# A change to a kernel

A Trainium2 kernel in Tile for eight cores. Each change is traced through the code before it is run; then its result is given, and at the end why.

## The inputs

From the reference program:

~~~python
D_MODEL = 1024
BATCH = 1
SEQ = 1024
DEPTH = 1
MEM_LEN = 256
NORM_EPS = 1e-5
D_FF = 2816
SSD_WIDTH = D_MODEL // 2
DIFF_WIDTH = D_MODEL - SSD_WIDTH
SSD_HEAD_DIM = 64
SSD_HEADS = SSD_WIDTH // SSD_HEAD_DIM
SSD_GROUPS = 2
SSD_STATE = 128
SSD_CONV = 5
SSD_CHUNK = 128
SSD_CONV_DIM = SSD_WIDTH + 2 * SSD_GROUPS * SSD_STATE
DIFF_HEADS = 4
DIFF_HEAD_DIM = DIFF_WIDTH // (2 * DIFF_HEADS)
DIFF_V_DIM = 2 * DIFF_HEAD_DIM
ROPE_THETA = 500000.0
ROPE_DIM = DIFF_HEAD_DIM // 4
Q_BLOCK = 128
XATTN_HEADS = 4
XATTN_HEAD_DIM = D_MODEL // XATTN_HEADS
IN_SSD = SSD_WIDTH + SSD_CONV_DIM + 2 * SSD_HEADS
IN_DIFF = 3 * DIFF_WIDTH
D_IN_PROJ = IN_SSD + IN_DIFF
kernel_name = "hybrid_ssd_diffattn_macaron_encoder"
~~~

The reference program's inputs, by name, type and shape, before any split over the cores:

~~~text
x: bfloat16 [1, 1024, 1024]
mem: bfloat16 [1, 256, 1024]
ffn1_norm_g: bfloat16 [1, 1024]
ffn1_w_gate: bfloat16 [1, 1024, 2816]
ffn1_w_up: bfloat16 [1, 1024, 2816]
ffn1_w_down: bfloat16 [1, 2816, 1024]
mix_norm_g: bfloat16 [1, 1024]
w_in: bfloat16 [1, 1024, 3088]
conv_w: bfloat16 [1, 5, 1024]
conv_b: bfloat16 [1, 1024]
dt_bias_fwd: bfloat16 [1, 8]
dt_bias_bwd: bfloat16 [1, 8]
A_log_fwd: bfloat16 [1, 8]
A_log_bwd: bfloat16 [1, 8]
D_skip: bfloat16 [1, 8]
ssd_norm_g: bfloat16 [1, 512]
lambda_q1: bfloat16 [1, 64]
lambda_k1: bfloat16 [1, 64]
lambda_q2: bfloat16 [1, 64]
lambda_k2: bfloat16 [1, 64]
diff_subln_g: bfloat16 [1, 128]
w_out: bfloat16 [1, 1024, 1024]
xattn_norm_g: bfloat16 [1, 1024]
mem_norm_g: bfloat16 [1, 1024]
xattn_w_q: bfloat16 [1, 1024, 1024]
xattn_w_kv: bfloat16 [1, 1024, 2048]
xattn_w_o: bfloat16 [1, 1024, 1024]
ffn2_norm_g: bfloat16 [1, 1024]
ffn2_w_gate: bfloat16 [1, 1024, 2816]
ffn2_w_up: bfloat16 [1, 1024, 2816]
ffn2_w_down: bfloat16 [1, 2816, 1024]
final_norm_g: bfloat16 [1024]
~~~

## The kernel

This version passes the check below. Parts that the changes do not touch are left out, as marked.

~~~python
import math
import numpy as np
import ml_dtypes
import concourse.bass as bass
import concourse.tile as tile
from concourse import libnrt, mybir
BF = mybir.dt.bfloat16
F32 = mybir.dt.float32
HF = mybir.dt.float16
AF = mybir.ActivationFunctionType
OP = mybir.AluOpType
AX = mybir.AxisListType
GROUPS = [list(range(8))]
EPS = 1e-5
DBG = None
def input_shard_spec():
    pair = ("core_a", "core_b")
    return {
        "x": (None, pair, None),
        "ffn1_w_gate": (None, None, "hbm"),
        "ffn1_w_up": (None, None, "hbm"),
        "ffn1_w_down": (None, "hbm", None),
        "ffn2_w_gate": (None, None, "hbm"),
        "ffn2_w_up": (None, None, "hbm"),
        "ffn2_w_down": (None, "hbm", None),
        "xattn_w_q": (None, "hbm", pair),
        "xattn_w_o": (None, pair, "hbm"),
    }
def _bf(a):
    return np.asarray(a, dtype=np.float32).astype(ml_dtypes.bfloat16)
def _tables():
    i = np.arange(128)
    row, col = i[:, None], i[None, :]
    mats = [row == col, row <= col, row >= col, row > col, row < col]
    for k in (0, 1, 3, 4):
        mats.append(0.5 * (row == col + k - 2))
    mats.append((row % 16) == col)
    cb = np.concatenate([m.astype(np.float32) for m in mats], axis=1)
    inv = 1.0 / (500000.0 ** (np.arange(0, 16, 2, dtype=np.float32) / np.float32(16)))
    ang = np.arange(1024, dtype=np.float32)[:, None] * inv[None, :].astype(np.float32)
    c, s = np.cos(ang), np.sin(ang)
    rope = np.concatenate([c, c, -s, s], axis=1).astype(np.float32)
    halo = np.zeros((8, 33, 2, 128), np.float32)
    halo[:, 32, 0, :] = 1
    for r in range(8):
        if r > 0:
            halo[r, 2 * (r - 1), 0, 0] = 1
            halo[r, 2 * (r - 1) + 1, 0, 1] = 1
            halo[r, 2 * (r - 1) + 1, 1, 0] = 1
        if r < 7:
            halo[r, 16 + 2 * (r + 1), 0, 127] = 1
            halo[r, 16 + 2 * (r + 1), 1, 126] = 1
            halo[r, 16 + 2 * (r + 1) + 1, 1, 127] = 1
    e = np.arange(8)
    cc = np.zeros((128, 16 + 16 + 256 + 16), np.float32)
    cp = i // 16
    cc[:, 0:8] = cp[:, None] < e[None, :]
    cc[:, 8:16] = cp[:, None] > e[None, :]
    cc[:, 16:32] = (i % 16)[:, None] == np.arange(16)[None, :]
    cc[0:8, 32:160] = e[:, None] > cp[None, :]
    cc[0:8, 160:288] = e[:, None] < cp[None, :]
    cc[0:8, 288:296] = e[:, None] < e[None, :]
    cc[0:8, 296:304] = e[:, None] > e[None, :]
    return cb, rope, halo, cc
def kernel(tc, ins, outs):
    nc = tc.nc
    V, A, P, T, S = nc.vector, nc.scalar, nc.gpsimd, nc.tensor, nc.sync
    cb_np, rope_np, halo_np, cc_np = _tables()
    cb_d = nc.inline_tensor(cb_np.astype(np.float16), name="cb_tab")
    rope_d = nc.inline_tensor(rope_np, name="rope_tab")
    halo_d = nc.inline_tensor((0.5 * halo_np).reshape(264, 256).astype(np.float16), name="halo_tab")
    cc_d = nc.inline_tensor(cc_np, name="cc_tab")
    pid = nc.sync.partition_id()
    par = pid % 2
    hx = pid // 2
    import contextlib
    es = contextlib.ExitStack()
    with es:
        cst = es.enter_context(tc.tile_pool(name="cst", bufs=1))
        wdp = es.enter_context(tc.tile_pool(name="wdp", bufs=1))
        ring = es.enter_context(tc.tile_pool(name="ring", bufs=6))
        t4p = es.enter_context(tc.tile_pool(name="t4p", bufs=1))
        xfp = es.enter_context(tc.tile_pool(name="xfp", bufs=2))
        t2p = es.enter_context(tc.tile_pool(name="t2p", bufs=10))
        t10p = es.enter_context(tc.tile_pool(name="t10p", bufs=1))
        smp = es.enter_context(tc.tile_pool(name="smp", bufs=16))
        dgp = es.enter_context(tc.tile_pool(name="dgp", bufs=5))
        pp1 = es.enter_context(tc.psum_pool(name="pp1", bufs=4))
        pp2 = es.enter_context(tc.psum_pool(name="pp2", bufs=2))
        def t2(shape, dt=HF, name="t2"):
            return t2p.tile(shape, dt, name=name, tag="t2")
        def sm(w, name="sm"):
            return smp.tile([128, w], F32, name=name, tag="sm")
        def p1(shape, dt=F32, name="p1"):
            return pp1.tile(shape, dt, name=name, tag="p1")
        def p2(shape, dt=F32, name="p2"):
            return pp2.tile(shape, dt, name=name, tag="p2")
        kv_all = cst.tile([128, 8, 1024], HF, name="kv_all")
        m_all = cst.tile([128, 8, 1024], HF, name="m_all")
        n_all = cst.tile([128, 8, 1024], HF, name="n_all")
        part1 = cst.tile([128, 1024], HF, name="part1")
        halo = cst.tile([33, 2, 1024], HF, name="halo")
        sx = cst.tile([128, 1024], HF, name="sx")
        prev = cst.tile([128, 1024], HF, name="prev")
        tots = cst.tile([8, 16], F32, name="tots")
        part2 = part1
        loads = []
        SYNC = mybir.DependencyInfo(mybir.DependencyClass.Sync, mybir.DependencyReason.DATA)
        def after(inst, dep):
            tc.add_manual_dep(inst.ins, dep.ins.name, SYNC, reason="load order")
        def ld(out, in_, gate=None, lag=4):
            d = S.dma_start(out=out, in_=in_)
            if len(loads) >= lag:
                after(d, loads[-lag])
            if gate is not None:
                after(d, gate)
            loads.append(d)
            return d
        cb = cst.tile([128, 10, 128], HF, name="cb")
        x_own = t2([128, 1024], BF, "x_own")
        x_par = t2([128, 1024], BF, "x_par")
        grow1 = cst.tile([8, 128], BF, name="grow1")
        gu_s = [ins[f"ffn1_w_{k}"][0].rearrange("(t p) f -> p t f", p=128) for k in ("gate", "up")]
        gu0 = ring.tile([128, 8, 2, 256], BF, name="gu", tag="ring")
        ld(gu0[:, 0:4, 0, :], gu_s[0][:, 0:4, 0:256])
        S.dma_start(out=x_own[:], in_=ins["x"][0, bass.ds(par * 128, 128), :])
        S.dma_start(out=x_par[:], in_=ins["x"][0, bass.ds(128 - par * 128, 128), :])
        A.dma_start(out=cb[:, 0, :], in_=cb_d[:, 0:128])
        convr = n_all[0:1, 0:5, :].bitcast(BF)
        A.dma_start(out=convr, in_=ins["conv_w"][0:1, :, :])
        A.dma_start(out=halo[32:33, 0, :].bitcast(BF), in_=ins["conv_b"][:, :])
        A.dma_start(out=grow1[:], in_=ins["ffn1_norm_g"][0].rearrange("(r p) -> r p", p=128))
        ident = cb[:, 0, :]
        Tle, Tge, Ggt, Glt = (cb[:, i, :] for i in (1, 2, 3, 4))
        ones = cst.tile([128, 128], HF, name="ones")
        V.memset(ones[:], 1.0)
        mhalf = cst.tile([128, 4], F32, name="mhalf")
        V.memset(mhalf[:], -0.5)
        rmul = cst.tile([128, 3], F32, name="rmul")
        for i, v in enumerate((32.0, 4.0, 16.0)):
            V.memset(rmul[:, i:i + 1], v)
        dummy = cst.tile([128, 4], F32, name="dummy")
        A.activation(out=dummy[:, 0:1], in_=mhalf[:, 0:1], func=AF.Silu)
        identb = cst.tile([128, 128], BF, name="identb")
        V.tensor_copy(out=identb[:], in_=ident)
        convw = cst.tile([128, 5, 1024], BF, name="convw")
        P.partition_broadcast(convw[:], convr)
        V.memset(halo[32:33, 1, :], 0.0)
        A.activation(out=halo[32:33, 0, :], in_=halo[32:33, 0, :].bitcast(BF), func=AF.Copy)
        gcol = cst.tile([128, 45], F32, name="gcol")
        gps1 = p1([128, 8], BF, name="gps1")
        T.transpose(gps1[:], grow1[:], identb[0:8, 0:8])
        V.tensor_copy(out=gcol[:, 0:8], in_=gps1[:])
        ET = mybir.EngineType
        msched = contextlib.ExitStack()
        msched.enter_context(tc.manual_schedule(engines={ET.PE, ET.DVE, ET.Activation, ET.Pool}))
        def rstd_of(ssq, n, w, name="rstd"):
            r = sm(w, name)
            V.tensor_scalar(out=r[:], in0=ssq, scalar1=n * EPS, scalar2=None, op0=OP.add)
            P.tensor_tensor(out=r[:], in0=r[:], in1=mhalf[:, 0:w], op=OP.pow)
            return r
        def diag_of(r, mul, name="diag"):
            d = dgp.tile([128, 128], HF, name=name, tag="diag")
            V.tensor_scalar(out=d[:], in0=ident, scalar1=r, scalar2=mul, op0=OP.mult, op1=OP.mult)
            return d
        def sumsq(src):
            acc = sm(2, "acc")
            junk = t2([128, 1024], BF, "junk")
            A.activation(out=junk[:, 0:512], in_=src[:, 0:512], func=AF.Square, accum_out=acc[:, 0:1])
            V.scalar_tensor_tensor(out=junk[:, 512:1024], in0=src[:, 512:1024], scalar=1.0, in1=src[:, 512:1024],
                                   op0=OP.mult, op1=OP.mult, accum_out=acc[:, 1:2])
            r = sm(1, "rstd")
            V.scalar_tensor_tensor(out=r[:], in0=acc[:, 0:1], scalar=1024 * EPS, in1=acc[:, 1:2], op0=OP.add, op1=OP.add)
            P.tensor_tensor(out=r[:], in0=r[:], in1=mhalf[:, 0:1], op=OP.pow)
            return r
        hs2 = [slice(0, 512), slice(512, 1024)]
        def fold_half(xb, goff, dst, j):
            ps = p1([128, 4, 128], HF, name="nT")
            for b in range(4):
                kt = 4 * j + b
                T.transpose(ps[:, b, :], xb[:, kt * 128:(kt + 1) * 128], ident)
            V.tensor_tensor(out=dst[:, 4 * j:4 * j + 4, :], in0=ps[:],
                            in1=gcol[:, goff + 4 * j:goff + 4 * j + 4].unsqueeze(2).broadcast_to([128, 4, 128]), op=OP.mult)
        def fold_sq(xb, acc, j):
            junk = t2([128, 512], BF, "junk")
            A.activation(out=junk[:], in_=xb[:, hs2[j]], func=AF.Square, accum_out=acc[:, j:j + 1])
        def fold_rs(acc):
            r = sm(1, "rstd")
            V.scalar_tensor_tensor(out=r[:], in0=acc[:, 0:1], scalar=1024 * EPS, in1=acc[:, 1:2], op0=OP.add, op1=OP.add)
            P.tensor_tensor(out=r[:], in0=r[:], in1=mhalf[:, 0:1], op=OP.pow)
            rs = sm(3, "rs3")
            P.tensor_tensor(out=rs[:], in0=r[:, 0:1].broadcast_to([128, 3]), in1=rmul[:], op=OP.mult)
            return rs
        def send_to(cc, dst_of, src, sem_of, target_of, gather=None):
            for arm in tc.SwitchCoreId([mybir.EngineType.Pool], n=128):
                r = arm.logical % 8
                base = arm.logical - r
                dp = libnrt.logical_to_physical_core_id(base + target_of(r), 0)
                if gather is None or r != 0:
                    pa = libnrt.PhysicalAddress.from_phys(dp, node_id=0)
                    mask = libnrt.get_dma_mask_from_physical(int(arm) % 128, dp)
                    cc.remote_dma(dst_of(r), src, remote_sem=sem_of(r), pid=pa.pnc, routing_id=pa.rid, dma_engine_mask=mask)
                else:
                    for q in range(1, 8):
                        n = bin(libnrt.get_dma_mask_from_physical(libnrt.logical_to_physical_core_id(base + q, 0), dp)).count("1")
                        cc.wait_inc(sem_of(q), n, acquire=[gather(q)])
        def load_gu(nm, c):
            a = c * 256
            w = 128 if c == 5 else 256
            t = gu0 if nm == "ffn1" and c == 0 else ring.tile([128, 8, 2, 256], BF, name="gu", tag="ring")
            for i, k in enumerate(("gate", "up")):
                src = ins[f"{nm}_w_{k}"][0].rearrange("(t p) f -> p t f", p=128)
                for q in range(2):
                    if nm == "ffn1" and c + i + q == 0:
                        continue
                    ld(t[:, 4 * q:4 * q + 4, i, 0:w], src[:, 4 * q:4 * q + 4, a:a + w], lag=8 if nm == "ffn1" else 4)
            return t
        def load_wd(nm, wd, gate=None):
            src = ins[f"{nm}_w_down"][0].rearrange("(t p) m -> p t m", p=128)
            for a in range(0, 11, 2):
                b = min(a + 2, 11)
                ld(wd[:, a:b, :], src[:, a:b, :], gate=gate, lag=8 if nm == "ffn1" else 4)
        rsb = cst.tile([128, 2, 128], HF, name="rsb")
        def row_of(r):
            ps = p1([128, 128], name="row")
            T.matmul(ps[:], ones[:], diag_of(r, 32.0)[:], start=True, stop=True)
            return ps
        def ffn(gu, wd, cc, sems, part, xres, fin, early, mid_at, hook=lambda k: None, mid=lambda: None, half=None):
            act = t10p.tile([128, 11, 256], HF, name="act", tag="t10")
            prev_ft = []
            def mm(ps, ft, a, b, lo=0, hi=8):
                w = gu[ft // 2]
                o = (ft % 2) * 128
                for i in range(2):
                    for kt in range(lo, hi):
                        T.matmul(ps[:, i, a * 128:b * 128], w[:, kt, i, o:o + 128], hT[:, a:b, kt, :], start=kt == 0, stop=kt == 7)
            def product():
                if prev_ft:
                    ft, sg, gus = prev_ft.pop()
                    V.tensor_tensor(out=act[:, ft, :], in0=sg[:], in1=gus[:, 1, :], op=OP.mult)
            def finish(ps, ft):
                gus = t2([128, 2, 256], HF, "gus")
                V.tensor_tensor(out=gus[:], in0=ps[:], in1=rsb[:].rearrange("p a b -> p (a b)").unsqueeze(1).broadcast_to([128, 2, 256]), op=OP.mult)
                sg = t2([128, 256], HF, "sg")
                A.activation(out=sg[:], in_=gus[:, 0, :], func=AF.Silu)
                product()
                prev_ft.append((ft, sg, gus))
                hook(ft)
            first = []
            if half is not None:
                for lo in (0, 4):
                    for ft in range(early):
                        if lo == 0:
                            first.append(p2([128, 2, 512], name="gups")[:, :, 0:256])
                        mm(first[ft], ft, 0, 1, lo, lo + 4)
                    if lo == 0:
                        half()
                mid()
            for ft in range(early if half is None else 0):
                ps = p1([128, 2, 256], name="gups")
                mm(ps, ft, 0, 1)
                first.append(ps)
                if ft == mid_at and half is None:
                    mid()
            for ft in range(early):
                mm(first[ft], ft, 1, 2)
                if ft + 100 == mid_at:
                    mid()
                finish(first[ft], ft)
            for ft in range(early, 11):
                ps = p1([128, 2, 256], name="gups")
                mm(ps, ft, 0, 2)
                finish(ps, ft)
            product()
            def down(tk, hf, mid=None):
                h = hs2[hf]
                ps = p1([128, 512], name="down")
                for ft in range(11):
                    if ft == 5 and mid is not None:
                        mid()
                    T.matmul(ps[:], act[:, ft, tk * 128:(tk + 1) * 128], wd[:, ft, h], start=ft == 0, stop=ft == 10)
                return ps
            snd = t2([128, 1024], HF, "snd")
            hook("pre")
            for hf in range(2):
                h = hs2[hf]
                ps = down(1, hf)
                A.activation(out=snd[:, h], in_=ps[:], func=AF.Copy, scale=0.5)
                send_to(cc, lambda r: part[:, h], snd[:, h], lambda r: sems[hf], lambda r: r ^ 1)
                cc.wait_inc(sems[hf], 16, acquire=[part[:, h]])
            xr = xfp.tile([128, 1024], F32, name="xr", tag="xf")
            def xadd(hf):
                V.tensor_tensor(out=xr[:, hs2[hf]], in0=xres[:, hs2[hf]], in1=part[:, hs2[hf]], op=OP.add)
            fin(lambda hf, mid=None: down(0, hf, mid), xadd, xr)
        hT = cst.tile([128, 2, 8, 128], HF, name="hT")
        gb = lambda o, n: gcol[:, o:o + n].unsqueeze(2).broadcast_to([128, n, 128])
        xps = []
        for i, xt in enumerate((x_own, x_par)):
            for j in range(2):
                ps = p1([128, 4, 128], BF, name="xT")
                for b in range(4):
                    kt = 4 * j + b
                    T.transpose(ps[:, b, :], xt[:, kt * 128:(kt + 1) * 128], identb[:])
                xps.append(ps)
        for q in (0, 2, 3):
            V.tensor_tensor(out=hT[:, q // 2, 4 * (q % 2):4 * (q % 2) + 4, :], in0=xps[q][:], in1=gb(4 * (q % 2), 4), op=OP.mult)
        for b in range(4):
            A.activation(out=hT[:, 0, 4 + b, :], in_=xps[1][:, b, :], func=AF.Copy, scale=gcol[:, 4 + b:5 + b])
        acc4 = sm(4, "acc4")
        r2 = sm(2, "r2")
        for i, xt in enumerate((x_own, x_par)):
            junk = t2([128, 1024], BF, "junk")
            A.activation(out=junk[:, 0:512], in_=xt[:, 0:512], func=AF.Square, accum_out=acc4[:, i:i + 1])
            V.scalar_tensor_tensor(out=junk[:, 512:1024], in0=xt[:, 512:1024], scalar=1.0, in1=xt[:, 512:1024],
                                   op0=OP.mult, op1=OP.mult, accum_out=acc4[:, 2 + i:3 + i])
        V.scalar_tensor_tensor(out=r2[:], in0=acc4[:, 0:2], scalar=1024 * EPS, in1=acc4[:, 2:4], op0=OP.add, op1=OP.add)
        pow0 = P.tensor_tensor(out=r2[:], in0=r2[:], in1=mhalf[:, 0:2], op=OP.pow)
        gu1 = [load_gu("ffn1", c) for c in range(6)]
        wd1 = wdp.tile([128, 11, 1024], BF, name="wd", tag="wd")
        load_wd("ffn1", wd1)
        with tc.issue_after(pow0.ins):
            grow = cst.tile([37, 128], BF, name="grow")
            gsrc = [("mix_norm_g", 0, 8), ("xattn_norm_g", 8, 8), ("mem_norm_g", 16, 8),
                    ("ffn2_norm_g", 24, 8), ("ssd_norm_g", 32, 4), ("diff_subln_g", 36, 1)]
            for nm, o, n in gsrc:
                P.dma_start(out=grow[o:o + n, :], in_=ins[nm][0].rearrange("(r p) -> r p", p=128))
            pv16 = cst.tile([128, 40], BF, name="pv16")
            for nm, o, n in (("dt_bias_fwd", 0, 8), ("dt_bias_bwd", 8, 8), ("A_log_fwd", 16, 8), ("A_log_bwd", 24, 8), ("D_skip", 32, 8)):
                P.dma_start(out=pv16[:, o:o + n], in_=ins[nm][0].partition_broadcast(128))
            lams = cst.tile([128, 4, 64], BF, name="lams")
            for i, nm in enumerate(("lambda_q1", "lambda_k1", "lambda_q2", "lambda_k2")):
                P.dma_start(out=lams[:, i, :], in_=ins[nm][0].partition_broadcast(128))
        rope = cst.tile([128, 32], F32, name="rope")
        hsel = cst.tile([33, 2, 128], HF, name="hsel")
        cct = cst.tile([128, 304], F32, name="cct")
        hident = cst.tile([128, 128], HF, name="hident")
        V.tensor_scalar(out=hident[:], in0=ident, scalar1=0.5, scalar2=None, op0=OP.mult)
        cc1 = tc.collective(replica_groups=GROUPS, shared_outs=[t[:] for t in (
            part1, kv_all, m_all, n_all, sx, prev, tots)] + [halo[0:32]], sems=10)
        with cc1 as cc:
            s_part, s_part2, s_kv, s_m, s_n, s_hp, s_hn, s_sx, s_pv, s_tot = cc.sems
            win = ins["w_in"][0].rearrange("(t p) c -> p t c", p=128)
            wdt = cst.tile([128, 8, 16], BF, name="wdt")
            def load_win(c0, n=512, **kw):
                t = ring.tile([128, 8, n], BF, name="win", tag="ring")
                for q in range(4):
                    ld(t[:, 2 * q:2 * q + 2, :], win[:, 2 * q:2 * q + 2, c0:c0 + n], **kw)
                return t
            ld(cb[:, 1:10, :], cb_d[:, 128:1280].rearrange("p (a b) -> p a b", b=128))
            ld(rope[:], rope_d[bass.ds(pid * 128, 128), :])
            memb = [t2([128, 1024], BF, "mem%d" % i) for i in range(2)]
            for i in range(2):
                ld(memb[i][:], ins["mem"][0, i * 128:(i + 1) * 128, :])
            w_k = load_win(2064)
            w_v = load_win(2576)
            ld(wdt[:], win[:, :, 1536:1552])
            w_bc = load_win(1024)
            w_x = load_win(512)
            ld(hsel[:], halo_d[bass.ds(pid * 33, 33), :].rearrange("p (a b) -> p a b", b=128))
            ld(cct[:], cc_d[:, :])
            w_q = load_win(1552)
            def load_late(halo_gate):
                wkv_s = ins["xattn_w_kv"][0].rearrange("(t p) c -> p t c", p=128)
                xin = ring.tile([128, 2, 1024], BF, name="xin", tag="ring")
                wxq = xin[:, 0, :].rearrange("p (a b) -> p a b", a=4)
                ld(wxq, ins["xattn_w_q"][0].rearrange("(t p) c -> p t c", p=128), gate=halo_gate, lag=2)
                wxo = xin[:, 1, :].rearrange("p (a b) -> p a b", a=2)
                ld(wxo, ins["xattn_w_o"][0].rearrange("(t p) c -> p t c", p=128), lag=2)
                wkv = ring.tile([128, 8, 2, 256], BF, name="wkv", tag="ring")
                for i in range(2):
                    for q in range(2):
                        ld(wkv[:, 4 * q:4 * q + 4, i, :], wkv_s[:, 4 * q:4 * q + 4, bass.ds(hx * 256 + i * 1024, 256)], lag=2)
                wout_s = ins["w_out"][0].rearrange("(t p) m -> p t m", p=128)
                wout = []
                for i in range(2):
                    t = ring.tile([128, 4, 1024], BF, name="wout", tag="ring")
                    for q in range(4):
                        ld(t[:, q, :], wout_s[:, 4 * i + q, :], lag=2)
                    wout.append(t)
                return wkv, wxq, wxo, wout
            memT = cst.tile([128, 8, 256], HF, name="memT")
            md = {}
            def hook(k):
                if k == "pre":
                    A.activation(out=dummy[:, 1:2], in_=mhalf[:, 0:1], func=AF.Exp)
                    gps = p1([128, 37], BF, name="gps")
                    T.transpose(gps[:], grow[:], identb[0:37, 0:37])
                    V.tensor_copy(out=gcol[:, 8:45], in_=gps[:])
                    rr = [sumsq(memb[i]) for i in range(2)]
                    for i in range(2):
                        md[i] = diag_of(rr[i][:, 0:1], 32.0)
            def mem_T(i):
                ps = p2([128, 8, 128], name="mT")
                for kt in range(8):
                    T.matmul(ps[:, kt, :], memb[i][:, kt * 128:(kt + 1) * 128], md[i][:], start=True, stop=True)
                return ps
            def mem_G(i, ps):
                V.tensor_tensor(out=memT[:, :, i * 128:(i + 1) * 128], in0=ps[:],
                                in1=gcol[:, 24:32].unsqueeze(2).broadcast_to([128, 8, 128]), op=OP.mult)
            h2 = t4p.tile([128, 8, 128], HF, name="h2", tag="t4")
            xb1 = t2([128, 1024], HF, "xb")
            acc1 = sm(2, "acc")
            x1 = xfp.tile([128, 1024], F32, name="x1", tag="xf")
            held = {}
            def fin1(down, xadd, xr):
                def half(hf, ps, out):
                    V.scalar_tensor_tensor(out=out[:, hs2[hf]], in0=ps[:], scalar=0.5, in1=xr[:, hs2[hf]], op0=OP.mult, op1=OP.add)
                xadd(0)
                d0 = down(0)
                half(0, d0, xb1)
                xadd(1)
                d1 = down(1, lambda: fold_half(xb1, 8, h2, 0))
                fold_sq(xb1, acc1, 0)
                half(1, d1, xb1)
                psk = p1([128, 512], name="projk")
                for kt in range(4):
                    T.matmul(psk[:], h2[:, kt, :], w_k[:, kt, :], start=kt == 0, stop=False)
                fold_half(xb1, 8, h2, 1)
                fold_sq(xb1, acc1, 1)
                held["mem"] = [mem_T(0), mem_T(1)]
                held["rs"] = fold_rs(acc1)
                for kt in range(4, 8):
                    T.matmul(psk[:], h2[:, kt, :], w_k[:, kt, :], start=False, stop=kt == 7)
                for hf, d in enumerate((d0, d1)):
                    half(hf, d, x1)
                mem_G(0, held["mem"][0])
                held["psk"] = psk[:]
            def rows1():
                ps = [row_of(r2[:, i:i + 1]) for i in range(2)]
                A.activation(out=rsb[:, 0, :], in_=ps[0][:], func=AF.Copy)
                V.tensor_copy(out=rsb[:, 1, :], in_=ps[1][:])
            ffn(gu1, wd1, cc, (s_part, s_part2), part1, x_own, fin1, 2, 100, hook, rows1)
            if DBG: DBG("x1", x1)
            mx = wdp.tile([128, 11, 1024], HF, name="mx", tag="wd")
            xs = mx[:, 0, :]
            E2 = [mx[:, 1 + d, :].rearrange("p (g h l) -> p g h l", g=2, h=4) for d in range(2)]
            xdt = mx[:, 3, :].rearrange("p (d f) -> p d f", d=2)
            xsD = mx[:, 4, 0:512]
            BCT = mx[:, 4, 512:1024].rearrange("p (a b) -> p a b", a=4)
            sz = mx[:, 5, 0:512]
            qT = mx[:, 5, 512:1024].rearrange("p (a b) -> p a b", a=4)
            xdd = mx[:, 6, :].rearrange("p (g d f) -> p g d f", g=2, d=2)
            st = mx[:, 7, :]
            ua2 = [mx[:, 8 + d, :].rearrange("p (h l) -> p h l", h=8) for d in range(2)]
            cbm2 = [mx[:, 10, 256 * d:256 * d + 256].rearrange("p (g l) -> p g l", g=2) for d in range(2)]
            yb = mx[:, 10, 512:1024]
            pvs = mx[:, 7, :]
            aexp = sm(16, "aexp")
            dtf = sm(16, "dtf")
            ab = cst.tile([128, 16], HF, name="ab")
            coef = cst.tile([128, 48], HF, name="coef")
            tot = cst.tile([1, 16], F32, name="tot")
            dec = cst.tile([128, 32], F32, name="dec")
            rt = cst.tile([8, 2, 8, 8], F32, name="rt")
            we = cst.tile([128, 2, 8, 8], HF, name="we")
            WI = cst.tile([128, 16, 8, 16], HF, name="WI")
            nlam = cst.tile([128, 1], F32, name="nlam")
            ymT = cst.tile([128, 8, 128], HF, name="ymT")
            ob = cst.tile([128, 4, 128], HF, name="ob")
            yd = xfp.tile([128, 512], F32, name="yd", tag="xf")
            xw = t10p.tile([128, 5, 1024], HF, name="xw", tag="t10")
            kvT = xw[:, 2, :].rearrange("p (i e f) -> p i e f", i=2, e=2)
            wqT = xw[:, 3, :].rearrange("p (e d f) -> p e d f", e=2, d=4)
            m_mine = xw[:, 4, :].rearrange("p (a b) -> p a b", a=4)
            n_mine = xw[:, 0, :].rearrange("p (a b) -> p a b", a=2)
            def bc3(c, n):
                return c.unsqueeze(2).broadcast_to([c.shape[0], c.shape[1], n])
            def proj(w, n=512, ps=None):
                if ps is None:
                    ps = p1([128, n], name="proj")[:]
                for kt in range(8):
                    T.matmul(ps, h2[:, kt, :], w[:, kt, 0:n], start=kt == 0, stop=kt == 7)
                return ps
            def rotate(ps, scale):
                qx = t2([128, 512], HF, "qx")
                A.activation(out=qx[:], in_=ps, func=AF.Copy, scale=scale)
                v = ps.rearrange("p (g d) -> p g d", d=64)
                m = t2([128, 2, 8, 16], F32, "ropem")
                C = rope[:, 0:16].unsqueeze(1).broadcast_to([128, 8, 16])
                V.scalar_tensor_tensor(out=m[:, 0], in0=v[:, :, 0:16], scalar=scale, in1=C, op0=OP.mult, op1=OP.mult)
                for a, b in ((0, 8), (8, 0)):
                    V.scalar_tensor_tensor(out=m[:, 1, :, a:a + 8], in0=v[:, :, b:b + 8], scalar=scale,
                                           in1=rope[:, 16 + a:24 + a].unsqueeze(1).broadcast_to([128, 8, 8]),
                                           op0=OP.mult, op1=OP.mult)
                V.tensor_tensor(out=qx[:].rearrange("p (g d) -> p g d", d=64)[:, :, 0:16], in0=m[:, 0], in1=m[:, 1], op=OP.add)
                return qx
            def transp4(src, name):
                ps = p1([128, 4, 128], HF, name=name)
                for i in range(4):
                    T.transpose(ps[:, i, :], src[:, i * 128:(i + 1) * 128], ident)
                return ps
            def transp4(src, name):
                ps = p1([128, 4, 128], HF, name=name)
                for i in range(4):
                    T.transpose(ps[:, i, :], src[:, i * 128:(i + 1) * 128], ident)
                return ps
            ossq = sm(4, "ossq")
            Pt, Dt, At = {}, {}, {}
            def sc_mm(h, t):
                ps = p2([128, 2, 512], name="sc")
                for j in range(2):
                    T.matmul(ps[:, j, :], qT[t * 64:(t + 1) * 64, h, :],
                             kv_all[t * 64:(t + 1) * 64, 4 * j:4 * j + 4, h * 128:(h + 1) * 128], start=True, stop=True)
                Pt[h, t] = ps
            def sc_max(h, t):
                nm = sm(1, "nm")
                V.tensor_reduce(out=nm[:], in_=Pt[h, t][:].rearrange("p a b -> p (a b)"), axis=AX.X, op=OP.max, negate=True)
                Pt[h, t] = (Pt[h, t], nm)
            def sc_exp(h, t):
                ps, nm = Pt[h, t]
                pr = t2([128, 1024], HF, "pr")
                su = sm(1, "su")
                A.activation(out=pr[:], in_=ps[:].rearrange("p a b -> p (a b)"), func=AF.Exp, bias=nm[:], accum_out=su[:])
                Pt[h, t] = (pr, su)
            def scores(h, t):
                sc_mm(h, t)
                sc_max(h, t)
                sc_exp(h, t)
            def soft(h):
                for t in range(2):
                    rsm = sm(1, "rsm")
                    V.reciprocal(out=rsm[:], in_=Pt[h, t][1][:])
                    dg = dgp.tile([128, 128], HF, name="dg", tag="diag")
                    V.tensor_scalar(out=dg[:], in0=ident, scalar1=rsm[:], scalar2=1.0 if t == 0 else nlam[:], op0=OP.mult, op1=OP.mult)
                    Dt[h, t] = dg
            def amat(h, mid=lambda: None, big=False):
                aT = t2([128, 8, 128], HF, "aT")
                if big:
                    two = p2([128, 2, 4, 128], name="pa2")
                    pas = [two[:, 0], two[:, 1]]
                else:
                    pas = [p1([128, 4, 128], name="pa") for _ in range(2)]
                for j in range(2):
# ... lines 534 to 539 left out
                V.tensor_copy(out=aT[:, 0:4, :], in_=pas[0][:])
                A.activation(out=aT[:, 4:8, :], in_=pas[1][:], func=AF.Copy)
                At[h] = aT
            def value(h):
                po = p1([128, 128], name="po")
                for r in range(8):
                    T.matmul(po[:], At[h][:, r, :], kv_all[:, r, 512 + h * 128:640 + h * 128], start=r == 0, stop=r == 7)
                oj = t2([128, 128], BF, "oj")
                A.activation(out=oj[:], in_=po[:], func=AF.Square, accum_out=ossq[:, h:h + 1])
                A.activation(out=ob[:, h, :], in_=po[:], func=AF.Copy)
            def decay(d):
                for g in range(2):
                    pe = p1([128, 512], name="pe")
                    T.matmul(pe[:], (Ggt, Glt)[d], ua2[d][:, 4 * g:4 * g + 4, :], start=True, stop=True)
                    A.activation(out=E2[d][:, g].rearrange("p h l -> p (h l)"), in_=pe[:], func=AF.Exp)
            def decay_m(d, eng):
                eng.tensor_tensor(out=E2[d], in0=E2[d], in1=cbm2[d].unsqueeze(2).broadcast_to([128, 2, 4, 128]), op=OP.mult)
            def conv_n(hf, mid=lambda: None):
                h = hs2[hf]
                pcv = p1([128, 512], name="pcv")
                for j, k in enumerate((0, 1, 3, 4)):
                    T.matmul(pcv[:], cb[:, 5 + j, :], xw[:, k, h], start=j == 0, stop=False)
                    if j == 2:
                        mid()
                T.matmul(pcv[:], hident[:], xw[:, 2, h], start=False, stop=False)
                return pcv
            def conv_h(hf, pcv):
                for j in range(2):
                    T.matmul(pcv[:], hsel[:, j, :], halo[:, j, hs2[hf]], start=False, stop=j == 1)
                tb = t2([128, 512], HF, "tb")
                A.activation(out=tb[:], in_=pcv[:], func=AF.Tanh)
                V.scalar_tensor_tensor(out=xs[:, hs2[hf]], in0=tb[:], scalar=1.0, in1=pcv[:], op0=OP.add, op1=OP.mult)
            def combine():
                for g in range(2):
# ... lines 574 to 579 left out
                    if g == 0:
                        A.activation(out=pvs[:, 0:512], in_=pcm[:], func=AF.Copy)
                    else:
                        V.tensor_copy(out=pvs[:, 512:1024], in_=pcm[:])
                inc = cc.remote_dma_broadcast_einops(prev[:], pvs, remote_sem=s_pv, rearrange="R (S n) f -> S (R n) f", sizes={"n": 16})
                cc.wait_inc(s_pv, inc, acquire=[prev[:]])
            def pre_kv(i):
                ps = p1([128, 2, 256], name="pkv")
                for e in range(2):
                    for kt in range(8):
                        T.matmul(ps[:, e, :], wkv[:, kt, i, e * 128:(e + 1) * 128], memT[:, kt, :], start=kt == 0, stop=kt == 7)
                return lambda: A.activation(out=kvT[:, i], in_=ps[:], func=AF.Copy)
            def pre_wq():
                ps = p1([128, 2, 4, 128], BF, name="pwq")
                for e in range(2):
                    for d in range(4):
                        T.transpose(ps[:, e, d, :], wxq[:, d, e * 128:(e + 1) * 128], identb[:])
                A.activation(out=wqT, in_=ps[:], func=AF.Copy)
            def pre_m():
                for dd in range(2):
                    ps = p1([128, 2, 256], name="pm")
                    for d in range(2):
                        for e in range(2):
                            T.matmul(ps[:, d, :], wqT[:, e, 2 * dd + d, :], kvT[:, 0, e, :], start=e == 0, stop=e == 1)
                    A.activation(out=m_mine[:, 2 * dd:2 * dd + 2, :], in_=ps[:], func=AF.Copy)
                inc = cc.remote_dma_broadcast_einops(m_all[:], m_mine.rearrange("p a b -> p (a b)"), remote_sem=s_m, repeat="R p f -> S p R f")
                cc.wait_inc(s_m, inc, acquire=[m_all[:]])
            def pre_n():
                for kt in range(2):
                    ps = p1([128, 512], name="pn")
                    for e in range(2):
                        T.matmul(ps[:], kvT[:, 1, e, kt * 128:(kt + 1) * 128], wxo[:, e, :], start=e == 0, stop=e == 1)
                    A.activation(out=n_mine[:, kt, :], in_=ps[:], func=AF.Copy)
                inc = cc.remote_dma_broadcast_einops(n_all[:], n_mine.rearrange("p a b -> p (a b)"), remote_sem=s_n, repeat="R p f -> S p R f")
                cc.wait_inc(s_n, inc, acquire=[n_all[:]])
            if True:
                rs2 = held["rs"]
# ... lines 617 to 622 left out
                pkt = transp4(kx, "kT")
                A.activation(out=kv_mine[:, 512:1024], in_=psv, func=AF.Copy, scale=rsA)
                kvg = V.tensor_copy(out=kv_mine[:, 0:512].rearrange("p (h k) -> p h k", h=4), in_=pkt[:])
                inc = cc.remote_dma_broadcast_einops(kv_all[:], kv_mine[:], remote_sem=s_kv, repeat="R p f -> S p R f")
# ... lines 627 to 638 left out
                ps = proj(w_bc)
                A.activation(out=xbc[:, 512:1024], in_=ps, func=AF.Copy, scale=rsA)
                mem_G(1, held["mem"][1])
                V.scalar_tensor_tensor(out=dtf[:], in0=u[:], scalar=0.0, in1=lg[:], op0=OP.max, op1=OP.add)
# ... lines 643 to 652 left out
                ps = proj(w_x)
                A.activation(out=xbc[:, 0:512], in_=ps, func=AF.Copy, scale=rsA)
                pcu = p1([128, 48], name="pcu")
                for i, (l, a0) in enumerate(((Ggt, 0), (Glt, 8), (Tle, 0), (Tge, 8))):
                    T.matmul(pcu[:, 8 * i:8 * i + 8], l, ab[:, a0:a0 + 8], start=True, stop=True)
                T.matmul(pcu[0:1, 32:48], ones[:, 0:1], ab[:], start=True, stop=True)
                def taps(k, hf):
                    V.tensor_tensor(out=xw[:, k:k + 2, hs2[hf]], in0=xbc[:, hs2[hf]].unsqueeze(1).broadcast_to([128, 2, 512]),
                                    in1=convw[:, k:k + 2, hs2[hf]], op=OP.mult)
                taps(0, 1)
                taps(3, 1)
# ... lines 664 to 667 left out
                taps(0, 0)
                inc = cc.remote_dma_broadcast_einops(halo[0:16], xw[126:128, 0:2, :], remote_sem=s_hp, repeat="R p k c -> S (R p) k c")
                cc.wait_inc(s_hp, inc, acquire=[halo[0:16]])
                taps(3, 0)
                inc = cc.remote_dma_broadcast_einops(halo[16:32], xw[0:2, 3:5, :], remote_sem=s_hn, repeat="R p k c -> S (R p) k c")
                cc.wait_inc(s_hn, inc, acquire=[halo[16:32]])
                hg = V.tensor_tensor(out=xw[:, 2, :], in0=xbc[:], in1=convw[:, 2, :], op=OP.mult)
                wkv, wxq, wxo, wout = load_late(hg)
                for d, tri in enumerate((Tle, Tge)):
# ... lines 677 to 689 left out
                def first_scores():
                    sc_mm(0, 0)
                    sc_max(0, 0)
                    sc_exp(0, 0)
                    sc_mm(0, 1)
                    sc_max(0, 1)
                pc0 = conv_n(0, first_scores)
                def wi(d):
                    P.tensor_tensor(out=WI[:, 8 * d:8 * d + 8].rearrange("p a c n -> p (a c) n"),
                                    in0=bc3(we[:, d].rearrange("p h c -> p (h c)"), 16),
                                    in1=cb[:, 9, 0:16].unsqueeze(1).broadcast_to([128, 64, 16]), op=OP.mult)
                def xd(eng, d):
                    eng.tensor_tensor(out=xdd[:, :, d, :].rearrange("p g (h q) -> p g h q", q=64),
                                      in0=xs[:, 0:512].rearrange("p (g h q) -> p g h q", g=2, q=64),
                                      in1=coef[:, 16 + 8 * d:24 + 8 * d].rearrange("p (g h) -> p g h", g=2).unsqueeze(3).broadcast_to([128, 2, 4, 64]),
                                      op=OP.mult)
# ... lines 706 to 727 left out
                for g in range(2):
                    pst = p1([128, 512], name="pst")
                    T.matmul(pst[:], xs[:, 512 + g * 128:640 + g * 128], xdd[:, g].rearrange("p d f -> p (d f)"), start=True, stop=True)
                    if g == 0:
                        A.activation(out=st[:, 0:512], in_=pst[:], func=AF.Copy)
                    else:
                        V.tensor_copy(out=st[:, 512:1024], in_=pst[:])
# ... lines 735 to 756 left out
                def third():
                    sc_exp(2, 1)
                    sc_mm(3, 0)
# ... lines 760 to 820 left out
                x2 = xfp.tile([128, 1024], F32, name="x2", tag="xf")
                xb2 = t2([128, 1024], HF, "xb")
                acc2 = sm(2, "acc")
                h3 = t4p.tile([128, 8, 128], HF, name="h3", tag="t4")
# ... lines 825 to 827 left out
                def wo(hf, lo, hi):
                    for n in range(lo, hi):
                        kt = order[n]
                        T.matmul(pso[hf], ymT[:, kt, :], wout[kt // 4][:, kt % 4, hs2[hf]], start=n == 0, stop=n == 7)
# ... lines 832 to 837 left out
                def sc3(hp, lo):
                    for kt in range(lo, lo + 4):
                        T.matmul(psc[hp][:].rearrange("p a b -> p (a b)"), h3[:, kt, :],
                                 mv[:, 2 * hp:2 * hp + 2, kt // 4, (kt % 4) * 256:(kt % 4) * 256 + 256], start=kt == 0, stop=kt == 7)
                def x2_half(hf):
                    V.tensor_tensor(out=xb2[:, hs2[hf]], in0=pso[hf], in1=x1[:, hs2[hf]], op=OP.add)
                    fold_sq(xb2, acc2, hf)
# ... lines 845 to 858 left out
        with tc.collective(replica_groups=GROUPS, shared_outs=[kv_all[:], hT[:, 1], rsb[:, 1], part2[:]], sems=12) as cc:
# ... lines 860 to 862 left out
            gfin = cst.tile([128, 1024], BF, name="gfin")
            ld(gfin[:], ins["final_norm_g"][:].partition_broadcast(128), lag=2)
            xm = sm(4, "xm")
            xsum = sm(4, "xsum")
# ... lines 867 to 878 left out
            for hp in range(2):
# ... lines 880 to 887 left out
                if hp == 0:
                    A.activation(out=pT[:, 0:4, :], in_=ps[:], func=AF.Copy)
                else:
                    V.tensor_copy(out=pT[:, 4:8, :], in_=ps[:])
# ... lines 892 to 895 left out
            def px(hf, lo, hi):
                for j in range(lo, hi):
                    T.matmul(pxo[hf][:], pT[:, j, :], n_all[:, 2 * (j // 2) + hf, (j % 2) * 512:(j % 2) * 512 + 512], start=j == 0, stop=j == 7)
            def x3_half(hf):
                V.tensor_tensor(out=xb3[:, hs2[hf]], in0=pxo[hf][:], in1=x2[:, hs2[hf]], op=OP.add)
                fold_sq(xb3, acc3, hf)
            def h4_half(hf):
                fold_half(xb3, 32, hT[:, 0], hf)
                send_to(cc, lambda r: hT[:, 1, 4 * hf:4 * hf + 4, :].rearrange("p a b -> p (a b)"),
                        hT[:, 0, 4 * hf:4 * hf + 4, :].rearrange("p a b -> p (a b)"), lambda r: (s_h0, s_h1)[hf], lambda r: r ^ 1)
                cc.wait_inc((s_h0, s_h1)[hf], 16, acquire=[hT[:, 1, 4 * hf:4 * hf + 4, :]])
# ... lines 907 to 912 left out
            x3 = xfp.tile([128, 1024], F32, name="x3", tag="xf")
# ... lines 914 to 917 left out
            wd2 = wdp.tile([128, 11, 1024], BF, name="wd", tag="wd")
            r3 = sm(1, "rstd")
            def rows2():
                V.scalar_tensor_tensor(out=r3[:], in0=acc3[:, 0:1], scalar=1024 * EPS, in1=acc3[:, 1:2], op0=OP.add, op1=OP.add)
                P.tensor_tensor(out=r3[:], in0=r3[:], in1=mhalf[:, 0:1], op=OP.pow)
                ps = row_of(r3[:, 0:1])
                A.activation(out=rsb[:, 0, :], in_=ps[:], func=AF.Copy)
                send_to(cc, lambda r: rsb[:, 1, :], rsb[:, 0, :], lambda r: s_rs, lambda r: r ^ 1)
                cc.wait_inc(s_rs, 16, acquire=[rsb[:, 1]])
                for hf in range(2):
                    V.tensor_tensor(out=x3[:, hs2[hf]], in0=pxo[hf][:], in1=x2[:, hs2[hf]], op=OP.add)
                gate = V.tensor_scalar(out=gfin[:], in0=gfin[:], scalar1=32.0, scalar2=None, op0=OP.mult)
                if DBG: DBG("x3", x3)
                load_wd("ffn2", wd2, gate)
            def fin2(down, xadd, x4):
                xr = x4
                def half(hf, ps):
                    V.scalar_tensor_tensor(out=x4[:, hs2[hf]], in0=ps[:], scalar=0.5, in1=xr[:, hs2[hf]], op0=OP.mult, op1=OP.add)
# ... lines 936 to 948 left out
                if DBG: DBG("x4", x4)
                A.activation(out=of[:, 0:512], in_=x4g[:], func=AF.Copy, scale=rf[:])
                V.scalar_tensor_tensor(out=of[:, 512:1024], in0=x4[:, 512:1024], scalar=rf[:, 0:1], in1=gfin[:, 512:1024], op0=OP.mult, op1=OP.mult)
            ffn(gu2, wd2, cc, (s_p2, s_p3), part2, x3, fin2, 2, 0, mid=rows2, half=lambda: h4_half(1))
# ... lines 953 to 958 left out
~~~

## The check

Each version is built for the chip and then run in the instruction-level simulator with its race detector on. The run must end, and the outputs must be finite and agree with the reference within bounds. A version can fail by a data race, a semaphore race, a deadlock, NaN or inf, wrong values, a read of memory that it has not written, or a refusal by the build. The simulator fills memory that was never written with NaN and refuses most reads of bytes that still belong to an earlier tile. Tile gives a tile its slot at its first write; tiles of one tag take their slots in the order in which the code first writes them, while other ready work may be reordered; a deadlock over slots is found when the kernel is built.

## Change 1, to the kernel above

~~~diff
--- before.py
+++ after.py
@@ -126,8 +126,8 @@
         S.dma_start(out=x_own[:], in_=ins["x"][0, bass.ds(par * 128, 128), :])
         S.dma_start(out=x_par[:], in_=ins["x"][0, bass.ds(128 - par * 128, 128), :])
         A.dma_start(out=cb[:, 0, :], in_=cb_d[:, 0:128])
-        convr = n_all[0:1, 0:5, :].bitcast(BF)
-        A.dma_start(out=convr, in_=ins["conv_w"][0:1, :, :])
+        V.memset(halo[32:33, 1, :], 0.0)
+        P.tensor_copy(out=halo[32:33, 0, :], in_=halo[32:33, 0, :].bitcast(BF))
         A.dma_start(out=halo[32:33, 0, :].bitcast(BF), in_=ins["conv_b"][:, :])
         A.dma_start(out=grow1[:], in_=ins["ffn1_norm_g"][0].rearrange("(r p) -> r p", p=128))
         ident = cb[:, 0, :]
@@ -144,9 +144,6 @@
         identb = cst.tile([128, 128], BF, name="identb")
         V.tensor_copy(out=identb[:], in_=ident)
         convw = cst.tile([128, 5, 1024], BF, name="convw")
-        P.partition_broadcast(convw[:], convr)
-        V.memset(halo[32:33, 1, :], 0.0)
-        A.activation(out=halo[32:33, 0, :], in_=halo[32:33, 0, :].bitcast(BF), func=AF.Copy)
         gcol = cst.tile([128, 45], F32, name="gcol")
         gps1 = p1([128, 8], BF, name="gps1")
         T.transpose(gps1[:], grow1[:], identb[0:8, 0:8])
@@ -330,6 +327,8 @@
             lams = cst.tile([128, 4, 64], BF, name="lams")
             for i, nm in enumerate(("lambda_q1", "lambda_k1", "lambda_q2", "lambda_k2")):
                 P.dma_start(out=lams[:, i, :], in_=ins[nm][0].partition_broadcast(128))
+            P.dma_start(out=convw[0:1], in_=ins["conv_w"][0:1, :, :])
+        P.partition_broadcast(convw[:], convw[0:1])
         rope = cst.tile([128, 32], F32, name="rope")
         hsel = cst.tile([33, 2, 128], HF, name="hsel")
         cct = cst.tile([128, 304], F32, name="cct")
~~~

### Trace

1. The diff, in order.
 - Hunk 1 drops `convr` (row 0 of `n_all`, 5×1024 viewed as BF) and its load on the Activation queue. It adds `V.memset(halo[32:33, 1, :], 0.0)` and a `P.tensor_copy` of `halo[32:33, 0, :]` onto itself, BF to HF, both placed before the `conv_b` DMA.
 - Hunk 2 removes the broadcast from `convr`, the old memset and the old Activation conversion.
 - Hunk 3 loads `convw[0:1]` by a Pool DMA inside `issue_after(pow0.ins)`, then broadcasts `convw[0:1]` over `convw[:]` in place on Pool.

2. Who writes `halo[32:33, 0, :]` before the new copy? `halo` is a `cst` tile, bufs=1, created by `halo = cst.tile([33, 2, 1024], HF, name="halo")`. Among the lines between there and the copy: `cb`, `x_own`, `x_par`, `grow1`, `gu0`, the `ld` of `gu0`, the two x loads, the `cb` load. None of these names `halo`. The only local writer of row 32, plane 0 is `A.dma_start(out=halo[32:33, 0, :].bitcast(BF), in_=ins["conv_b"][:, :])`, which now stands after the copy. The memset just before it covers plane 1 only, bytes 2048 to 4095 of the partition; the copy reads plane 0, bytes 0 to 2047.

3. Could Tile reorder so that the DMA goes first? Dependencies are tracked from the order in which the code traces accesses. The copy reads and writes plane 0, then the DMA writes plane 0: the DMA gets a write-after-read and write-after-write edge on the copy. So the DMA waits for the copy; the reverse order is closed. The copy therefore reads 1024 elements of never-written SBUF, which the simulator holds as NaN.

4. Does anything refuse the copy earlier, at the build? Operand legality: Pool, SBUF to SBUF, 2-byte to 2-byte, start partition 32 on both sides, 1024 elements each. Pool has no limit against SBUF here. Writing the same tile that it reads, at equal addresses with equal width, is an in-place elementwise op, as the old Activation form was. A tile read before any write is a possible builder objection: slot assignment occurs at first write, and the memset on plane 1 is that first write, so the tile has a slot. Nothing printed refuses it.

5. If the read were let through, what follows? After the DMA, plane 0 holds raw bf16 bits in an HF tile, with no conversion left. `conv_h` multiplies `hsel[:, j, :]` by `halo[:, j, hs2[hf]]`, whose row 32 has weight 0.5 for j=0. The bias would be bf16 bits read as fp16: for example a bf16 0.1 (0x3DCD) reads as about 1.45. Those values are finite but wrong. That is a second consequence, met much later than the read.

6. Other places: the new load. `convw[0:1]` is `[1, 5, 1024]` BF, `ins["conv_w"][0:1, :, :]` the same source as before, no cast, so a Pool DMA is legal in this respect. The first reader of row 0 is `P.partition_broadcast(convw[:], convw[0:1])`, which gets a wait on the DMA's full completion count from Tile, since it reads the bytes that the DMA writes. Closed.

7. Does the in-place broadcast corrupt? Source is partition 0, destination all 128 including partition 0. Partition 0 is rewritten with its own value, so an overlap of source and destination on one partition stores the same bytes. The Trainium skill warns that Q7 cores are not ordered against each other between consecutive Pool instructions; here the producer is a DMA, not a Pool instruction, and the wait in step 6 covers it. The internals of one broadcast instruction are not stated, but identical bytes make any order harmless in value.

8. Position under `manual_schedule` with Pool in its engine set: the broadcast now follows `pow0` and the Pool loads in program order. Later Pool work, such as `fold_rs`, queues behind it. The DMA's ordering edge goes from `pow0` to it, and `pow0` depends on `r2`, `acc4` and the x loads, none of which needs `convw`. No cycle. The first `convw` readers are in `taps`, after the broadcast.

9. Removed `convr`: `n_all` loses an early writer and reader. It is next written by the collective's broadcast in `pre_n`, with `cc.wait_inc(s_n, inc, acquire=[n_all[:]])` before the reads in `px`. The prior use is not needed for that, so this closes.

10. Ranking. The copy on Pool reads plane 0 of row 32 before the only writer, and the dependency from step 3 holds the DMA behind it on every schedule. That read of unwritten memory comes first and is certain; the unconverted bias is a later consequence that would give finite wrong values if the read went unreported. The NaN that the copy produces is overwritten by the DMA, so it would not itself reach an output. The forecast is a read of never-written memory.

Verdict before the run: it reads memory that it has not written, or goes out of bounds (chance of passing: 3 in 100).

### Result

The version read memory that it had not written, or went out of bounds.

~~~text
concourse.bass_interp.WorkerFailure: Worker process crashed during simulation: 1 (exit code 1), 3 (exit code 1), 4 (exit code 1), 5 (exit code 1), 6 (exit code 1), 7 (exit code 1), 8 (exit code 1)
Worker 1 raised RuntimeError: Attempt to read data for sbuf tensor halo_133 (id: 10) accessed memory that's uninitialized
(The other workers' errors are in this exception's `raised`, and on stderr.)
~~~

## Trying a fix

Step 3 found it: tensor `halo_133` in Worker 1's message is `halo`, and the uninitialized read is the `P.tensor_copy` traced ahead of the `conv_b` load. The repair must trace that load first; moving the copy behind it keeps the conversion on Pool.

~~~diff
--- before.py
+++ after.py
@@ -128,6 +128,6 @@
         A.dma_start(out=cb[:, 0, :], in_=cb_d[:, 0:128])
         V.memset(halo[32:33, 1, :], 0.0)
+        A.dma_start(out=halo[32:33, 0, :].bitcast(BF), in_=ins["conv_b"][:, :])
         P.tensor_copy(out=halo[32:33, 0, :], in_=halo[32:33, 0, :].bitcast(BF))
-        A.dma_start(out=halo[32:33, 0, :].bitcast(BF), in_=ins["conv_b"][:, :])
         A.dma_start(out=grow1[:], in_=ins["ffn1_norm_g"][0].rearrange("(r p) -> r p", p=128))
         ident = cb[:, 0, :]
~~~

The copy now waits for the `conv_b` load and turns all 1024 initialized BF elements into HF values at equal addresses, so `conv_h` gets the bias. No tile or semaphore is added. The remaining risk is the change's in-place `P.partition_broadcast` of `convw[0:1]`, which the crash may have hidden: a check could refuse the overlap, although row 0 gets its own bytes back. That risk is small, so a pass is likely. Chance of passing: 88 in 100.

The patched version passed the check.

The run confirms that the copy may stand after the `conv_b` load, and that the in-place `P.partition_broadcast` passes in the simulator; the patched version was not run on a chip. The patch cures the fault with the one edge that the conversion needs. It gives up only the copy's place ahead of the load, and the conversion stays on Pool. No other printed place shows the same slip.

## Why change 1 failed

Tile takes dependencies from the order in which the code traces accesses, and the check refuses most reads of bytes that nothing has written, this copy's among them; the latter rule is the check's own. Before the change, the Activation conversion stood after the `conv_b` load, so that it waited for the load.

A chip would also compute with a wrong bias (not run), as the load would leave raw bf16 bits for `conv_h`; only a few values, such as 0 and 2.0, read the same in fp16.

The trace in hindsight. The forecast was right. Steps 2 and 3 decided it, and both hold. Recounted: plane 1 is bytes 2048 to 4095, and 0x3DCD read as fp16 is 1 + 461/1024, about 1.45.

The result settles the doubt in step 4: the build accepted the copy, since the failure arose in simulation. The second fault, the unconverted bias of step 5, is absent from the patched version, where the copy follows the load. The in-place broadcast of step 7 is kept there and passes in the simulator; that does not settle its behaviour on a chip.

To carry over. When an in-place conversion is moved, check that a write that covers the bytes it reads, here the load, still precedes it in the code; a memset of the neighbouring plane does not count, and Tile will hold the later load behind the early read.
